# A change to a kernel

A Trainium2 kernel in Tile for eight cores. Each change is traced through the code before it is run; then its result is given, and at the end why.

## The inputs

From the reference program:

~~~python
D_MODEL = 1024
BATCH = 1
SEQ = 512
DEPTH = 1
EPS = 1e-6
CONV_WIDTH = D_MODEL
CONV_K = 3
GDN_HEADS = 8
GDN_DK = 128
GDN_DV = 128
GDN_CONV_K = 4
GDN_CHUNK = 64
GDN_QK = GDN_HEADS * GDN_DK
GDN_VW = GDN_HEADS * GDN_DV
D_FF = 256 * ((8 * D_MODEL // 3 + 255) // 256)
FFN_CONV_K = 3
IN_SPLITS = (CONV_WIDTH, CONV_WIDTH, CONV_WIDTH, GDN_QK, GDN_QK, GDN_VW, GDN_VW, GDN_HEADS, GDN_HEADS, D_MODEL, D_MODEL)
IN_WIDTH = sum(IN_SPLITS)
kernel_name = "hybrid_shortconv_gdn_gated_merge_convffn"
_drawn_inputs = setup_float32
def setup_float32(seed: int = 0) -> dict:
    key = jax.random.key(0)
    ks = jax.random.split(key, 16)
    f32 = jnp.float32
    nrm = lambda k, shape, scale: jax.random.normal(k, shape, f32) * scale
    x = jax.random.normal(ks[0], (BATCH, SEQ, D_MODEL), f32)
    norm_mix_g = 1.0 + nrm(ks[1], (DEPTH, D_MODEL), 0.02)
    w_in = nrm(ks[2], (DEPTH, D_MODEL, IN_WIDTH), D_MODEL ** -0.5)
    conv_a_w = nrm(ks[3], (DEPTH, CONV_K, CONV_WIDTH), CONV_K ** -0.5)
    gdn_conv_w = nrm(ks[4], (DEPTH, GDN_CONV_K, 2 * GDN_QK + GDN_VW), GDN_CONV_K ** -0.5)
    gdn_A_log = jnp.log(jax.random.uniform(ks[5], (DEPTH, GDN_HEADS), f32, 1.0, 16.0))
    dt = jnp.exp(jax.random.uniform(ks[6], (DEPTH, GDN_HEADS), f32, np.log(1e-3), np.log(1e-1)))
    gdn_dt_bias = dt + jnp.log(-jnp.expm1(-dt))
    gdn_norm_g = 1.0 + nrm(ks[7], (DEPTH, GDN_DV), 0.02)
    w_a_out = nrm(ks[8], (DEPTH, CONV_WIDTH, D_MODEL), CONV_WIDTH ** -0.5)
    w_b_out = nrm(ks[9], (DEPTH, GDN_VW, D_MODEL), GDN_VW ** -0.5)
    w_o = nrm(ks[10], (DEPTH, D_MODEL, D_MODEL), D_MODEL ** -0.5)
    norm_ffn_g = 1.0 + nrm(ks[11], (DEPTH, D_MODEL), 0.02)
    w_up = nrm(ks[12], (DEPTH, D_MODEL, 2 * D_FF), D_MODEL ** -0.5)
    ffn_conv_w = nrm(ks[13], (DEPTH, FFN_CONV_K, 2 * D_FF), FFN_CONV_K ** -0.5)
    w_down = nrm(ks[14], (DEPTH, D_FF, D_MODEL), D_FF ** -0.5)
    norm_final_g = 1.0 + nrm(ks[15], (D_MODEL,), 0.02)
    return {"x": x, "norm_mix_g": norm_mix_g, "w_in": w_in, "conv_a_w": conv_a_w,
            "gdn_conv_w": gdn_conv_w, "gdn_A_log": gdn_A_log, "gdn_dt_bias": gdn_dt_bias,
            "gdn_norm_g": gdn_norm_g, "w_a_out": w_a_out, "w_b_out": w_b_out, "w_o": w_o,
            "norm_ffn_g": norm_ffn_g, "w_up": w_up, "ffn_conv_w": ffn_conv_w, "w_down": w_down,
            "norm_final_g": norm_final_g}
def setup_float32(seed=0):
    import zlib
    import numpy as np
    out = dict(_drawn_inputs(seed))
    spreads = {}
    factors = {'gdn_norm_g': 8.0, 'norm_ffn_g': 4.185, 'norm_final_g': 2.856}
    for name, (base, spread) in spreads.items():
        noise = np.random.default_rng([zlib.crc32(name.encode()), seed]).standard_normal(out[name].shape)
        drawn = base * np.exp(spread * noise) if base else spread * noise
        out[name] = __import__('jax').numpy.asarray(drawn.astype(out[name].dtype))
    for name, factor in factors.items():
        out[name] = (out[name] * factor).astype(out[name].dtype)
    return out
def setup_inputs():
    return {k: jnp.asarray(v).astype(jnp.bfloat16) for k, v in setup_float32(0).items()}
~~~

## The kernel

This version passes the check below.

~~~python
import numpy as np
import ml_dtypes
import concourse.tile as tile
import concourse.bass as bass
from concourse import mybir
from concourse.libnrt import PhysicalAddress
from concourse.replica_groups import get_dma_mask_from_physical, logical_to_physical_core_id
BF = mybir.dt.bfloat16
F32 = mybir.dt.float32
AF = mybir.ActivationFunctionType
OP = mybir.AluOpType
GROUPS = [list(range(8))]
EPS = 1e-6
FF = 352
FT = ((0, 128), (128, 128), (256, 96))
def input_shard_spec():
    return {}
def _consts():
    i = np.arange(128)[:, None]
    j = np.arange(128)[None, :]
    def off(b, r):
        return ((i // (r * b) == j // (r * b)) & (i // b > j // b)).astype(np.float32)
    tri = (i <= j).astype(np.float32)
    posm = np.where(j < i, 0.0, 1e30)
    negm = np.where(j >= i, 0.0, -1e30)
    comb = (i % 64 == j % 64).astype(np.float32)
    parts = [off(1, 2), off(2, 4), off(8, 4), off(32, 4), tri, posm, negm, comb]
    return np.concatenate([p.astype(np.float32) for p in parts], axis=1).astype(ml_dtypes.bfloat16)
def kernel(tc, ins, outs):
    nc = tc.nc
    with tc.manual_schedule():
        _body(tc, nc, ins, outs)
def _body(tc, nc, ins, outs):
    V, S, P, T, Q = nc.vector, nc.scalar, nc.gpsimd, nc.tensor, nc.sync
    mm = T.matmul
    with tc.sbuf_pool(name="sb", bufs=1) as sb, tc.psum_pool(name="ps", bufs=8) as pp:
        def st(name, shape, dt=BF):
            return sb.tile(shape, dt, name=name)
        def t2k(name, shape, dt=F32):
            return sb.tile(shape, dt, name=name, tag="t2k", bufs=13)
        def t1k(name, shape, dt=BF):
            return sb.tile(shape, dt, name=name, tag="t1k", bufs=30)
        def bank(name, dt=F32):
            return pp.tile([128, 512 if dt == F32 else 1024], dt, name=name, tag="ps")
        def after(dma, dep):
            tc.add_manual_dep(dma.ins, dep.ins.name, mybir.DependencyInfo(mybir.DependencyClass.Sync, mybir.DependencyReason.DATA), reason="pace")
        blk = lambda t, b: t[:, b * 128:(b + 1) * 128]
        f4 = lambda t: t[:].rearrange("p b s -> p (b s)")
        v8 = lambda t: t.rearrange("p (s f) -> p s f", f=64)
        def bc(m):
            return m.unsqueeze(1).to_broadcast([128, 4, 128])
        S.preload_act_table_set("natural_log_exp_and_others")
        c_rest = nc.inline_tensor(_consts(), name="c_rest")
        x = ins["x"]
        xs = sb.tile([128, 4, 1024], BF, name="xs", tag="big8")
        for b in range(4):
            Q.dma_start(out=xs[:, b, :], in_=x[0, b * 128:(b + 1) * 128, :])
        prm0 = st("prm0", [8, 128])
        prm1 = st("prm1", [8, 128])
        S.dma_start(out=prm0[:], in_=ins["norm_mix_g"][0].rearrange("(k p) -> k p", p=128))
        S.dma_start(out=prm1[:], in_=ins["norm_ffn_g"][0].rearrange("(k p) -> k p", p=128))
        warm = t1k("warm", [128, 512])
        V.memset(warm[:], 0.0)
        ident = st("ident", [128, 128])
        P.memset(ident[:], 1.0)
        P.affine_select(ident[:], ident[:], [[-1, 128]], OP.is_equal, 0.0, base=0, channel_multiplier=1)
        onesb = st("onesb", [128, 128])
        V.memset(onesb[:], 1.0)
        epst = st("epst", [128, 1], F32)
        V.memset(epst[:], EPS)
        nhalf = st("nhalf", [128, 4], F32)
        V.memset(nhalf[:], -0.5)
        pads = {}
        for n in ("kp", "qp", "vp"):
            pads[n] = st(n, [128, 515])
            V.memset(pads[n][:, 0:3], 0.0)
        up_ = st("up_", [128, 514])
        V.memset(up_[:, 0:2], 0.0)
        pads["up_"] = up_
        pid = Q.partition_id()
        w_in = ins["w_in"][0].rearrange("(k p) c -> p k c", p=128)
        def load_w(name, col):
            t = t2k(name, [128, 8, 128], BF)
            Q.dma_start(out=t[:], in_=w_in[:, :, bass.ds(pid * 128 + col, 128)])
            return t
        wk = load_w("wk", 4096)
        wab = st("wab", [128, 8, 16])
        Q.dma_start(out=wab[:], in_=w_in[:, :, 7168:7184])
        wq = load_w("wq", 3072)
        cst = st("cst", [128, 8, 128])
        Q.dma_start(out=cst[:], in_=c_rest[:, :].rearrange("p (a b) -> p a b", b=128))
        m1, m2, m8, m32, tri, posm, negm, comb = [cst[:, a, :] for a in range(8)]
        wv = load_w("wv", 5120)
        wz = load_w("wz", 6144)
        wcg = load_w("wcg", 1024)
        wxv = load_w("wxv", 2048)
        wbg = load_w("wbg", 0)
        gng = st("gng", [128, 128])
        Q.dma_start(out=gng[:], in_=ins["gdn_norm_g"][0].partition_broadcast(128))
        wg = st("wg", [128, 8, 256])
        Q.dma_start(out=wg[:], in_=w_in[:, :, bass.ds(pid * 256 + 7184, 256)])
        pidp = P.partition_id()
        prm2 = st("prm2", [16, 128])
        P.memset(prm2[:], 0.0)
        prm3 = st("prm3", [18, 128])
        P.memset(prm3[:], 0.0)
        gcw = ins["gdn_conv_w"][0].rearrange("t (g c) -> t g c", c=1024)
        P.dma_start(out=prm2[0:12, :], in_=gcw[:, :, bass.ds(pidp * 128, 128)])
        P.dma_start(out=prm2[12:15, :], in_=ins["conv_a_w"][0][:, bass.ds(pidp * 128, 128)])
        alog = st("alog", [128, 1])
        dtb = st("dtb", [128, 1])
        P.dma_start(out=dtb[:], in_=ins["gdn_dt_bias"][0, bass.ds(pidp, 1)].partition_broadcast(128))
        P.dma_start(out=alog[:], in_=ins["gdn_A_log"][0, bass.ds(pidp, 1)].partition_broadcast(128))
        every = st("every", [128, 8, 512])
        P.memset(every[:], 0.0)
        xrow = st("xrow", [64, 1024])
        Q.dma_start(out=xrow[:], in_=x[0, bass.ds(pid * 64, 64), :])
        def load_sq(name, key):
            ts = []
            src = ins[key][0].rearrange("(k p) c -> p k c", p=128)
            for h in range(4):
                t = sb.tile([128, 2, 1024], BF, name=f"{name}{h}", tag="wbig", bufs=15)
                Q.dma_start(out=t[:], in_=src[:, 2 * h:2 * h + 2, :])
                ts += [t[:, 0, :], t[:, 1, :]]
            return ts
        wa = load_sq("wa", "w_a_out")
        wb = load_sq("wb", "w_b_out")
        wo = load_sq("wo", "w_o")
        wu = st("wu", [128, 8, 2 * FF])
        gfin = st("gfin", [128, 512])
        def load_wu(i, dep):
            wup = ins["w_up"][0].rearrange("(k p) c -> p k c", p=128)
            after(Q.dma_start(out=wu[:, :, i * FF:(i + 1) * FF], in_=wup[:, :, bass.ds(pid * FF + i * 2816, FF)]), dep)
            if i == 1:
                for h in range(2):
                    Q.dma_start(out=gfin[h * 64:(h + 1) * 64, :], in_=ins["norm_final_g"][h * 512:(h + 1) * 512].partition_broadcast(64))
        wd = {}
        wdn = ins["w_down"][0].rearrange("(r f) c -> f r c", f=FF)
        wd_list = [(t, h) for t in range(3) for h in range(4)]
        def load_wd(cnt, dep=None):
            for _ in range(cnt):
                t, h = wd_list.pop(0)
                o, n = FT[t]
                w_ = sb.tile([128, 2, 1024], BF, name=f"wd{t}_{h}", tag="wbig", bufs=15)
                d = Q.dma_start(out=w_[0:n], in_=wdn[o:o + n, 2 * h:2 * h + 2, :])
                if dep is not None:
                    after(d, dep)
                for a in range(2):
                    wd[t, 2 * h + a] = w_[0:n, a, :]
        load_wd(3)
        pw = bank("pw")
        def warm_pe(n):
            for _ in range(n):
                mm(pw[:], warm[:, 0:128], warm[:], start=True, stop=True)
        warm_pe(4)
        prmT0 = st("prmT0", [128, 8], F32)
        xT = sb.tile([128, 4, 8, 128], BF, name="xT", tag="bigx")
        ss = st("ss", [128, 4], F32)
        r = st("r", [128, 4], F32)
        rhi = st("rhi", [128, 4])
        rlo = st("rlo", [128, 4])
        junk = st("junk", [128, 1024])
        prmT2 = st("prmT2", [128, 15], F32)
        dg = st("dg", [128, 12, 128])
        KT, QT, VT, CT = (1, 4, 7, 10), (0, 3, 6, 9), (2, 5, 8, 11), (12, 13, 14)
        junk3 = st("junk3", [128, 1024])
        V.scalar_tensor_tensor(junk3[:], xs[:, 0, :], 1.0 / 1024, xs[:, 0, :], OP.mult, OP.mult, accum_out=ss[:, 0:1])
        for b in range(1, 4):
            S.activation(junk[:], xs[:, b, :], AF.Square, scale=1.0 / 32, accum_out=ss[:, b:b + 1])
        S.activation(r[:], ss[:], AF.Ln, bias=epst[:])
        S.activation(r[:], r[:], AF.Exp, scale=-0.5)
        eA = st("eA", [128, 1], F32)
        S.activation(eA[:], alog[:], AF.Exp)
        for b in range(4):
            pth = []
            for hf in range(2):
                if b >= 2 or hf == 0:
                    pt = bank(f"ptx{b}{hf}", BF)
                pth.append(pt)
                for k in range(4 * hf, 4 * hf + 4):
                    T.transpose(pt[:, k * 128:(k + 1) * 128], xs[:, b, k * 128:(k + 1) * 128], ident[:])
            if b == 0:
                p0 = bank("pt0", BF)
                T.transpose(p0[:, 0:8], prm0[:], ident[0:8, 0:8])
                V.tensor_copy(prmT0[:], p0[:, 0:8])
            for hf in range(2):
                k0 = 4 * hf
                if b == 3 and hf == 0:
                    V.tensor_copy(rhi[:], r[:])
                    V.tensor_tensor(rlo[:], r[:], rhi[:], OP.subtract)
                if b == 3 and hf == 1:
                    for k in range(4, 8):
                        S.mul(xT[:, b, k, :], pth[1][:, k * 128:(k + 1) * 128], prmT0[:, k:k + 1])
                else:
                    V.tensor_tensor(xT[:, b, k0:k0 + 4, :], pth[hf][:, k0 * 128:(k0 + 4) * 128].rearrange("p (k s) -> p k s", s=128), prmT0[:, k0:k0 + 4].unsqueeze(2).to_broadcast([128, 4, 128]), OP.mult)
            if b == 1:
                p2 = bank("pt2", BF)
                T.transpose(p2[:, 0:16], prm2[0:16, :], ident[0:16, 0:16])
                V.tensor_copy(prmT2[:], p2[:, 0:15])
        for a in KT:
            P.tensor_scalar(dg[:, a, :], ident[:], prmT2[:, a:a + 1], None, OP.mult)
        I4 = t1k("I4", [128, 4, 128])
        P.tensor_copy(I4[:], bc(ident[:]))
        pk = bank("pk")
        pab = bank("pab")
        pabv = pab[:, 0:64].rearrange("p (b c) -> p b c", c=16)
        prb = bank("prb")
        for b in range(4):
            if b == 3:
                for n in range(4):
                    mm(blk(prb, n), rhi[:, n:n + 1].to_broadcast([128, 128]), ident[:], start=True, stop=False)
                    mm(blk(prb, n), rlo[:, n:n + 1].to_broadcast([128, 128]), ident[:], start=False, stop=True)
            def k_mm():
                for k in range(8):
                    mm(blk(pk, b), wk[:, k, :], xT[:, b, k, :], start=(k == 0), stop=(k == 7))
            if b < 3:
                k_mm()
            for k in range(8):
                mm(pabv[:, b, :], xT[:, b, k, :], wab[:, k, :], start=(k == 0), stop=(k == 7))
            if b == 3:
                k_mm()
        rbc = st("rbc", [128, 512], F32)
        S.copy(rbc[:], prb[:])
        def scaled(dst, ps):
            V.tensor_tensor(pads[dst][:, 3:], ps[:], rbc[:], OP.mult)
        dtf = st("dtf", [128, 1], F32)
        V.tensor_copy(dtf[:], dtb[:])
        pidv = V.partition_id()
        ab = st("ab", [128, 2, 4], F32)
        for h in range(2):
            V.tensor_tensor(ab[:, h, :].unsqueeze(2), pabv[:, :, bass.ds(pidv + 8 * h, 1)], r[:].unsqueeze(2), OP.mult)
        za = st("za", [128, 4], F32)
        V.tensor_scalar(za[:], ab[:, 0, :], dtf[:], None, OP.add)
        scaled("kp", pk)
        aba = st("aba", [128, 4], F32)
        ea = st("ea", [128, 4], F32)
        la = st("la", [128, 4], F32)
        eb = st("eb", [128, 4], F32)
        S.activation(aba[:], za[:], AF.Abs)
        S.activation(ea[:], aba[:], AF.Exp, scale=-1.0)
        S.activation(eb[:], ab[:, 1, :], AF.Exp, scale=-1.0)
        S.activation(la[:], ea[:], AF.Ln, bias=1.0)
        S.preload_act_table_set("exp_and_others")
        for a in VT:
            V.tensor_scalar(dg[:, a, :], ident[:], prmT2[:, a:a + 1], None, OP.mult)
        sp = st("sp", [128, 4], F32)
        V.scalar_tensor_tensor(sp[:], za[:], 0.0, la[:], OP.max, OP.add)
        g = st("g", [128, 4], F32)
        V.tensor_scalar(g[:], sp[:], eA[:], -1.0, OP.mult, OP.mult)
        ghi = st("ghi", [128, 4])
        glo = st("glo", [128, 4])
        V.tensor_copy(ghi[:], g[:])
        V.tensor_tensor(glo[:], g[:], ghi[:], OP.subtract)
        beta = st("beta", [128, 4], F32)
        V.tensor_scalar(eb[:], eb[:], 1.0, None, OP.add)
        V.reciprocal(beta[:], eb[:])
        r2 = t2k("r2", [128, 512])
        P.tensor_tensor(r2[:], rbc[:], rbc[:], OP.mult)
        rcv = st("rcv", [128, 8, 64])
        rcg = st("rcg", [128, 8, 2, 64])
        orc = st("orc", [128, 8, 64])
        rb2 = st("rb2", [128, 8, 64], F32)
        arc = [st(f"ar{t}", [128, 8, 64]) for t in range(3)]
        hT = sb.tile([128, 8, 8, 64], BF, name="hT", tag="big8")
        shared = [rcv[:], rcg[:], orc[:], hT[:], rb2[:]] + [a[:] for a in arc] + [every[:]]
        with tc.collective(replica_groups=GROUPS, shared_outs=shared, sems=15) as cc:
            _main(locals())
class _NS:
    pass
def _main(env):
    e = _NS()
    e.__dict__.update(env)
    tc, nc, cc, bank, st, t1k, t2k, mm, blk, v8, f4, bc, load_wd = e.tc, e.nc, e.cc, e.bank, e.st, e.t1k, e.t2k, e.mm, e.blk, e.v8, e.f4, e.bc, e.load_wd
    V, S, P, T, Q = nc.vector, nc.scalar, nc.gpsimd, nc.tensor, nc.sync
    ident, onesb, rbc, r, r2, pads, dg, xT = e.ident, e.onesb, e.rbc, e.r, e.r2, e.pads, e.dg, e.xT
    rcv, rcg, orc, hT, rb2, arc, every = e.rcv, e.rcg, e.orc, e.hT, e.rb2, e.arc, e.every
    sems = list(cc.sems)
    def exchange(out, in_, **kw):
        s = sems.pop(0)
        inc = cc.remote_dma_broadcast_einops(out, in_, remote_sem=s, **kw)
        cc.wait_inc(s, inc, acquire=[out])
    A2A = "R p S f -> S p R f"
    box = {}
    def lazy(name, dt=F32):
        def f():
            if name not in box:
                box[name] = bank(name, dt)
            return box[name]
        return f
    pend = []
    def flush():
        while pend:
            pend.pop(0)()
    def proj_units(w, c0, psn, done):
        def u(k):
            def f():
                mm(lazy(psn)()[:], w[:, k, c0:c0 + 128], xT[:, :, k, :], start=(k == 0), stop=(k == 7))
                if k == 7:
                    pend.append(done)
            return f
        return [u(k) for k in range(8)]
    qT = st("qT", [128, 512])
    qsq = t1k("qsq", [128, 512])
    qd = st("qd", [128, 512])
    vs = st("vs", [128, 4, 128])
    vb = st("vb", [128, 4, 128])
    zs = t1k("zs", [128, 4, 128])
    zg = st("zg", [128, 4, 128])
    e2 = st("e2", [128, 4], F32)
    AT = st("AT", [128, 4, 128])
    kT = st("kT", [128, 512])
    DT = st("DT", [128, 4, 128])
    eGbc = st("eGbc", [128, 512])
    kbg = st("kbg", [128, 4, 128])
    kdec = st("kdec", [128, 4, 128])
    rkb = st("rkb", [128, 4], F32)
    kgs = st("kgs", [128, 4], F32)
    eG = st("eG", [128, 12], F32)
    pay = st("pay", [128, 8, 64])
    payg = st("payg", [128, 8, 2, 64])
    cg2 = t2k("cg2", [128, 512])
    bgt = t1k("bgt", [128, 512])
    xsT = t1k("xsT", [128, 512])
    prmT1 = st("prmT1", [128, 8], F32)
    prmT3 = st("prmT3", [128, 18], F32)
    cqs = [t1k(f"cq{j}", [128, 512]) for j in range(4)]
    def q_tap(j):
        def f():
            S.mul(cqs[j][:], pads["qp"][:, j:j + 512], e.prmT2[:, 3 * j:3 * j + 1])
            if j in (1, 3):
                P.tensor_tensor(cqs[j][:], cqs[j][:], cqs[j - 1][:], OP.add)
            if j == 3:
                P.tensor_tensor(cqs[3][:], cqs[3][:], cqs[1][:], OP.add)
        return f
    def q_done():
        S.activation(qT[:], cqs[3][:], AF.Silu)
        V.tensor_tensor(qsq[:], qT[:], qT[:], OP.mult)
        P.tensor_tensor(qd[:], qT[:], eGbc[:], OP.mult)
    def v_unit(b):
        def f():
            for j, a in enumerate(e.VT):
                mm(blk(lazy("cv")(), b), pads["vp"][:, j + b * 128:j + b * 128 + 128], dg[:, a, :], start=(j == 0), stop=(j == 3))
            if b == 3:
                S.activation(f4(vs), box["cv"][:], AF.Silu)
                for n in range(4):
                    P.tensor_scalar(vb[:, n, :], vs[:, n, :], rkb[:, n:n + 1], None, OP.mult)
        return f
    def z_unit(b, hf):
        def f():
            for k in range(4 * hf, 4 * hf + 4):
                mm(blk(lazy("pz")(), b), xT[:, b, k, :], e.wz[:, k, :], start=(k == 0), stop=(k == 7))
            if hf == 1 and b == 3:
                for n in range(4):
                    S.activation(zs[:, n, :], blk(box["pz"], n), AF.Silu, scale=r[:, n:n + 1])
                P.tensor_tensor(zg[:], zs[:], bc(e.gng[:]), OP.mult)
        return f
    kn = t1k("kn", [128, 4, 128])
    def kn_unit():
        pkn = bank("pkn", BF)
        for b in range(4):
            T.transpose(blk(pkn, b), blk(kT, b), ident[:])
        V.tensor_copy(f4(kn), pkn[:, 0:512])
        for b in range(4):
            P.tensor_scalar(kbg[:, b, :], kn[:, b, :], kgs[:, b:b + 1], None, OP.mult)
        for b in range(4):
            P.tensor_scalar(kdec[:, b, :], kn[:, b, :], eG[:, 8 + b:9 + b], None, OP.mult)
    def qq_unit():
        psq = bank("psq")
        for b in range(4):
            mm(psq[:, b:b + 1], blk(qsq, b), onesb[:, 0:1], start=True, stop=True)
        V.tensor_scalar(e2[:], psq[:, 0:4], EPS, EPS * 128.0, OP.add, OP.mult)
    def kq_unit():
        pkq = bank("pkq")
        for b in range(4):
            mm(blk(pkq, b), blk(kT, b), blk(qT, b), start=True, stop=True)
        V.tensor_tensor(f4(AT), pkq[:], f4(DT), OP.mult)
    def cg_done():
        V.tensor_tensor(cg2[:], box["pcg"][:], r2[:], OP.mult)
    ca = [t1k(f"ca{j}", [128, 512]) for j in range(3)]
    def xv_done():
        V.tensor_tensor(e.up_[:, 2:], box["pxv"][:], cg2[:], OP.mult)
    def ca_tap(j):
        def f():
            S.mul(ca[j][:], e.up_[:, j:j + 512], e.prmT2[:, 12 + j:13 + j])
            if j > 0:
                V.tensor_tensor(ca[j][:], ca[j][:], ca[j - 1][:], OP.add)
        return f
    def bg_done():
        V.tensor_tensor(bgt[:], box["pbg"][:], rbc[:], OP.mult)
        V.tensor_tensor(pay[:], v8(ca[2][:]), v8(bgt[:]), OP.mult)
        exchange(rcv[:], pay[:], rearrange=A2A)
    def g_done(i):
        def f():
            gx = t2k(f"gx{i}", [128, 512])
            V.tensor_tensor(gx[:], box[f"pg{i}"][:], rbc[:], OP.mult)
            th = S.activation(payg[:, :, i, :], v8(gx[:]), AF.Tanh, scale=0.5)
            if i == 1:
                e.load_wu(1, th)
                exchange(rcg[:].rearrange("p r a f -> p r (a f)"), payg[:].rearrange("p s a f -> p s (a f)"), rearrange=A2A)
        return f
    def misc_unit():
        pt = bank("pt3", BF)
        T.transpose(pt[:, 0:18], e.prm3[:], ident[0:18, 0:18])
        T.transpose(pt[:, 64:72], e.prm1[:], ident[0:8, 0:8])
        def done():
            V.tensor_copy(prmT3[:], pt[:, 0:18])
            V.tensor_copy(prmT1[:], pt[:, 64:72])
        pend.append(done)
    def xs_unit():
        pxs = bank("pxs", BF)
        for k in range(8):
            T.transpose(pxs[:, k * 64:(k + 1) * 64], e.xrow[:, k * 128:(k + 1) * 128], ident[0:64, 0:64])
        pend.append(lambda: V.tensor_copy(xsT[:], pxs[:, 0:512]))
    first = []
    def mix_mm(ps, w, rhs, ms, ks, start, stop):
        for m in ms:
            for k in ks:
                i = mm(ps[:, (m % 4) * 64:(m % 4 + 1) * 64], w[k][:, m * 128:(m + 1) * 128], rhs(k), start=(start and k == ks[0] and m == ms[0]), stop=(stop and k == ks[-1] and m == ms[-1]))
                first.append(i)
    K8 = list(range(8))
    v42 = lambda t: t.rearrange("p (r t f) -> p r t f", t=2, f=64)
    t1 = t2k("t1", [128, 512])
    def ya_unit(h, j):
        def f():
            ps = lazy(f"pya{h}")()
            m = 4 * h + j
            for k in K8:
                mm(ps[:, j * 64:(j + 1) * 64], e.wa[k][:, m * 128:(m + 1) * 128], rcv[:, k, :], start=(k == 0), stop=(k == 7))
            if j == 3:
                c = slice(h * 256, h * 256 + 256)
                V.scalar_tensor_tensor(v42(t1[:, c]), rcg[:, 2 * h:2 * h + 2], 1.0, v42(ps[:, 0:256]), OP.add, OP.mult)
        return f
    def fl(f):
        def g():
            flush()
            f()
        return g
    units = []
    units += proj_units(e.wq, 0, "pq", lambda: e.scaled("qp", box["pq"]))
    units += proj_units(e.wv, 0, "pv", lambda: e.scaled("vp", box["pv"]))
    units += proj_units(e.wcg, 0, "pcg", cg_done)
    units += proj_units(e.wxv, 0, "pxv", xv_done)
    units += [kn_unit]
    units += [fl(v_unit(b)) for b in range(4)]
    units += [z_unit(b, h) for b in range(4) for h in range(2)]
    units += [qq_unit, kq_unit]
    units += proj_units(e.wbg, 0, "pbg", bg_done)
    units += proj_units(e.wg, 0, "pg0", g_done(0))
    units += proj_units(e.wg, 128, "pg1", g_done(1))
    units += [misc_unit, xs_unit]
    units += [ya_unit(h, j) for h in range(2) for j in range(4)]
    units = units[::-1]
    def fill(n):
        while n > 0 and units:
            units.pop()()
            n -= 1
    fill(3)
    pck = bank("pck")
    for j, a in enumerate(e.KT):
        mm(pck[:], dg[:, a, :], pads["kp"][:, j:j + 512], start=(j == 0), stop=(j == 3))
    thk = t1k("thk", [128, 512])
    S.activation(thk[:], pck[:], AF.Tanh, scale=0.5)
    V.scalar_tensor_tensor(kT[:], thk[:], 1.0, pck[:], OP.add, OP.mult)
    fill(3)
    ghi, glo = e.ghi, e.glo
    pG = bank("pG")
    for i, gg in enumerate((ghi, glo)):
        mm(pG[:, 0:4], e.tri, gg[:], start=(i == 0), stop=(i == 1))
    for i, gg in enumerate((ghi, glo)):
        mm(pG[:, 4:8], onesb[:], gg[:], start=(i == 0), stop=(i == 1))
    pGb = bank("pGb")
    for b in range(4):
        for i, gg in enumerate((ghi, glo)):
            mm(blk(pGb, b), gg[:, b:b + 1].to_broadcast([128, 128]), e.tri, start=(i == 0), stop=(i == 1))
    G = st("G", [128, 8], F32)
    V.tensor_copy(G[:], pG[:, 0:8])
    dd = t2k("dd", [128, 4, 128])
    dt_ = t2k("dt_", [128, 4, 128])
    pGbv = pGb[:].rearrange("p (b s) -> p b s", b=4)
    gd = st("gd", [128, 4], F32)
    ksq = t1k("ksq", [128, 512])
    for b in range(4):
        V.scalar_tensor_tensor(dd[:, b, :], pGbv[:, b, :], G[:, b:b + 1], e.posm, OP.subtract, OP.max)
        if b == 1:
            V.tensor_tensor(ksq[:], kT[:], kT[:], OP.mult)
    V.tensor_tensor(gd[:], G[:, 4:8], G[:, 0:4], OP.subtract)
    D = t1k("D", [128, 4, 128])
    S.activation(D[:], dd[:], AF.Exp, scale=-1.0)
    S.activation(eGbc[:], pGb[:], AF.Exp)
    S.activation(eG[:, 0:8], G[:], AF.Exp)
    S.activation(eG[:, 8:12], gd[:], AF.Exp)
    fill(3)
    pkk = bank("pkk")
    for b in range(4):
        mm(blk(pkk, b), blk(kT, b), blk(kT, b), start=True, stop=True)
    pss = bank("pss")
    for b in range(4):
        mm(pss[:, b:b + 1], ksq[:, b * 128:(b + 1) * 128], onesb[:, 0:1], start=True, stop=True)
    sse = st("sse", [128, 4], F32)
    V.tensor_scalar(sse[:], pss[:, 0:4], 4.0 * EPS, None, OP.add)
    rk2 = st("rk2", [128, 4], F32)
    V.reciprocal(rk2[:], sse[:])
    rk = st("rk", [128, 4], F32)
    cneg = st("cneg", [128, 4], F32)
    V.scalar_tensor_tensor(cneg[:], rk2[:], -1.0, e.beta[:], OP.mult, OP.mult)
    L = t1k("L", [128, 4, 128])
    for b in range(4):
        V.scalar_tensor_tensor(L[:, b, :], blk(pkk, b), cneg[:, b:b + 1], D[:, b, :], OP.mult, OP.mult)
    Lf = [t1k(f"Lf{a}", [128, 4, 128]) for a in range(4)]
    V.tensor_tensor(Lf[0][:], L[:], bc(e.m1), OP.mult)
    flush()
    P.tensor_tensor(rk[:], sse[:], e.nhalf[:], OP.pow)
    P.tensor_tensor(Lf[2][:], L[:], bc(e.m8), OP.mult)
    P.tensor_tensor(Lf[3][:], L[:], bc(e.m32), OP.mult)
    fill(12)
    I4 = e.I4
    pV = bank("pV")
    mm(pV[:], ident[:], f4(I4), start=True, stop=False)
    for b in range(4):
        mm(blk(pV, b), Lf[0][:, b, :], ident[:], start=False, stop=(b == 3))
    Vm = t1k("Vm0", [128, 4, 128])
    S.copy(f4(Vm), pV[:])
    q_tap(0)()
    q_tap(1)()
    V.tensor_tensor(Lf[1][:], L[:], bc(e.m2), OP.mult)
    Tm = t1k("Tm0", [128, 4, 128])
    V.tensor_tensor(Tm[:], Lf[0][:], I4[:], OP.add)
    V.scalar_tensor_tensor(kgs[:], cneg[:], -1.0, eG[:, 0:4], OP.mult, OP.mult)
    V.tensor_tensor(rkb[:], rk[:], e.beta[:], OP.mult)
    flush()
    fcw = e.ins["ffn_conv_w"][0]
    for ro, co in ((0, 0), (9, 2816)):
        P.dma_start(out=e.prm3[ro:ro + 6, :], in_=fcw[:, bass.ds(e.pidp * FF + co, 256)].rearrange("t (j c) -> t j c", c=128))
        P.dma_start(out=e.prm3[ro + 6:ro + 9, 0:96], in_=fcw[:, bass.ds(e.pidp * FF + co + 256, 96)])
    for rd in range(3):
        Lo = Lf[rd + 1]
        fill(4)
        pK = bank(f"pK{rd}")
        pN = bank(f"pN{rd}")
        for b in range(4):
            mm(blk(pK, b), Lo[:, b, :], Vm[:, b, :], start=True, stop=True)
        for b in range(4):
            mm(blk(pN, b), Vm[:, b, :], Lo[:, b, :], start=True, stop=True)
        K_ = t1k(f"K{rd}", [128, 4, 128])
        N_ = t1k(f"N{rd}", [128, 4, 128])
        V.tensor_copy(f4(K_), pK[:])
        S.copy(f4(N_), pN[:])
        flush()
        if rd == 0:
            q_tap(2)()
        if rd == 1:
            ca_tap(0)()
        fill(3)
        pY = bank(f"pY{rd}")
        pZ = bank(f"pZ{rd}")
        mm(pZ[:], ident[:], f4(I4), start=True, stop=False)
        for b in range(4):
            mm(blk(pY, b), K_[:, b, :], Tm[:, b, :], start=True, stop=True)
        for b in range(4):
            mm(blk(pZ, b), N_[:, b, :], K_[:, b, :], start=False, stop=(b == 3))
        Y_ = t1k(f"Y{rd}", [128, 4, 128])
        Z_ = t1k(f"Z{rd}", [128, 4, 128])
        V.tensor_tensor(f4(Y_), pY[:], f4(Tm), OP.add)
        S.copy(f4(Z_), pZ[:])
        flush()
        if rd == 0:
            for b in range(4):
                V.scalar_tensor_tensor(dt_[:, b, :], pGbv[:, b, :], G[:, b:b + 1], e.negm, OP.subtract, OP.min)
            S.activation(DT[:], dt_[:], AF.Exp)
            q_tap(3)()
        if rd == 1:
            ca_tap(1)()
        fill(3)
        pV = bank(f"pVn{rd}")
        for b in range(4):
            mm(blk(pV, b), Y_[:, b, :], Z_[:, b, :], start=True, stop=True)
        Vm = t1k(f"Vm{rd + 1}", [128, 4, 128])
        V.tensor_copy(f4(Vm), pV[:])
        if rd < 2:
            pT = bank(f"pTn{rd}")
            for b in range(4):
                mm(blk(pT, b), Z_[:, b, :], Y_[:, b, :], start=True, stop=True)
            Tm = t1k(f"Tm{rd + 1}", [128, 4, 128])
            S.copy(f4(Tm), pT[:])
            flush()
            if rd == 0:
                S.preload_act_table_set("silu_and_others")
            if rd == 1:
                q_done()
                ca_tap(2)()
    fill(4)
    pW = bank("pW")
    for b in range(4):
        mm(blk(pW, b), Vm[:, b, :], kbg[:, b, :], start=True, stop=True)
    pU = bank("pU")
    for b in range(4):
        mm(blk(pU, b), Vm[:, b, :], vb[:, b, :], start=True, stop=True)
    W_ = t1k("W_", [128, 4, 128])
    S.copy(f4(W_), pW[:])
    U_ = t1k("U_", [128, 4, 128])
    V.tensor_copy(f4(U_), pU[:])
    fill(4)
    pS = bank("pS0")
    mm(pS[:, 0:128], kdec[:, 0, :], U_[:, 0, :], start=True, stop=True)
    pM = bank("pM")
    for n in (1, 2):
        mm(blk(pM, n), W_[:, n, :], kdec[:, n, :], start=True, stop=True)
    pR = bank("pR")
    for b in range(4):
        mm(blk(pR, b), W_[:, b, :], AT[:, b, :], start=True, stop=True)
    Sst = [None, t1k("S1", [128, 128])]
    V.tensor_copy(Sst[1][:], pS[:, 0:128])
    MT = t1k("MT", [128, 4, 128])
    for n in (1, 2):
        V.scalar_tensor_tensor(MT[:, n, :], ident[:], eG[:, 4 + n:5 + n], blk(pM, n), OP.mult, OP.subtract)
    RT = t1k("RT", [128, 512])
    V.tensor_tensor(RT[:], qd[:], pR[:], OP.subtract)
    flush()
    oT = t1k("oT", [128, 512])
    of = t1k("of", [128, 4, 128])
    so = st("so", [128, 4], F32)
    fo = st("fo", [128, 4], F32)
    junk2 = st("junk2", [128, 128])
    def o_block(b):
        pO = bank(f"pO{b}")
        mm(pO[:, 0:128], AT[:, b, :], U_[:, b, :], start=True, stop=(b == 0))
        if b > 0:
            mm(pO[:, 0:128], blk(RT, b), Sst[b][:], start=False, stop=True)
        S.activation(junk2[:], pO[:, 0:128], AF.Square, scale=128.0 ** -0.5, accum_out=so[:, b:b + 1])
        P.tensor_tensor(fo[:, b:b + 1], so[:, b:b + 1], e2[:, b:b + 1], OP.add)
        P.tensor_tensor(fo[:, b:b + 1], fo[:, b:b + 1], e.nhalf[:, 0:1], OP.pow)
        return pO
    def o_fin(b, pO):
        V.scalar_tensor_tensor(of[:, b, :], pO[:, 0:128], fo[:, b:b + 1], zg[:, b, :], OP.mult, OP.mult)
    fill(2)
    prev = o_block(0)
    for n in (1, 2):
        fill(2)
        pS = bank(f"pS{n}")
        mm(pS[:, 0:128], kdec[:, n, :], U_[:, n, :], start=True, stop=False)
        mm(pS[:, 0:128], MT[:, n, :], Sst[n][:], start=False, stop=True)
        s_ = t1k(f"S{n + 1}", [128, 128])
        V.tensor_copy(s_[:], pS[:, 0:128])
        Sst.append(s_)
        fill(1)
        nxt = o_block(n)
        o_fin(n - 1, prev)
        prev = nxt
    fill(2)
    nxt = o_block(3)
    o_fin(2, prev)
    fill(2)
    poT = bank("poT", BF)
    for b in range(3):
        T.transpose(blk(poT, b), of[:, b, :], ident[:])
    o_fin(3, nxt)
    fill(4)
    T.transpose(blk(poT, 3), of[:, 3, :], ident[:])
    oc = V.tensor_copy(oT[:], poT[:, 0:512])
    flush()
    e.load_wu(0, oc)
    exchange(orc[:], v8(oT[:]), rearrange=A2A)
    fill(1000)
    flush()
    wu = e.wu
    t2 = t2k("t2", [128, 512])
    mix = t1k("mix", [128, 8, 64])
    mixf = mix[:].rearrange("p k f -> p (k f)")
    for h in range(2):
        c = slice(h * 256, h * 256 + 256)
        pyb = bank(f"pyb{h}")
        mix_mm(pyb, e.wb, lambda k: orc[:, k, :], range(4 * h, 4 * h + 4), K8, True, True)
        V.scalar_tensor_tensor(v42(t2[:, c]), rcg[:, 4 + 2 * h:6 + 2 * h], 1.0, v42(pyb[:, 0:256]), OP.add, OP.mult)
        V.tensor_tensor(mixf[:, c], t2[:, c], t1[:, c], OP.add)
    po = [bank(f"po{h}") for h in range(4)]
    for h in range(4):
        mix_mm(po[h], e.wo, lambda k: mix[:, k, :], range(2 * h, 2 * h + 2), K8[0:4], True, False)
    x1 = t2k("x1", [128, 8, 64])
    x1f = x1[:].rearrange("p k f -> p (k f)")
    x1b = st("x1b", [128, 8, 64])
    hx = t1k("hx", [128, 8, 64])
    sq1 = t1k("sq1", [128, 8, 64])
    S.preload_act_table_set("natural_log_exp_and_others")
    for h in range(4):
        c = slice(h * 128, h * 128 + 128)
        k2 = slice(2 * h, 2 * h + 2)
        mix_mm(po[h], e.wo, lambda k: mix[:, k, :], range(2 * h, 2 * h + 2), K8[4:8], False, True)
        o_ = (h % 2) * 128
        V.scalar_tensor_tensor(x1f[:, c], po[h][:, o_:o_ + 128], 0.5, xsT[:, c], OP.mult, OP.add)
        V.tensor_tensor(hx[:, k2], x1[:, k2], prmT1[:, k2].unsqueeze(2).to_broadcast([128, 2, 64]), OP.mult)
        exchange(hT[:, k2], hx[:, k2], repeat="R p k f -> S p k R f")
        S.activation(sq1[:].rearrange("p k f -> p (k f)")[:, c], x1f[:, c], AF.Square, scale=1.0 / 32)
    V.tensor_copy(x1b[:], x1[:])
    pw = bank("pw2")
    def warm_pe(n):
        for _ in range(n):
            mm(pw[:], e.junk[:, 0:128], e.junk[:, 0:512], start=True, stop=True)
    warm_pe(2)
    pn = bank("pn")
    for k in range(8):
        mm(pn[:, 0:64], onesb[:], sq1[:, k, :], start=(k == 0), stop=(k == 7))
    rn = st("rn", [128, 64], F32)
    S.activation(rn[:], pn[:, 0:64], AF.Ln, bias=e.epst[:])
    xi = S.activation(rn[:], rn[:], AF.Exp, scale=-0.5)
    exchange(rb2[:], rn[:], repeat="R p f -> S p R f")
    S.preload_act_table_set("silu_and_others")
    warm_pe(3)
    load_wd(5, xi)
    rb2f = rb2[:].rearrange("p r f -> p (r f)")
    hv = lambda k: hT[:, k].rearrange("p r f -> p (r f)")
    cw = lambda i, t, j: prmT3[:, 9 * i + (2 * j + t if t < 2 else 6 + j):9 * i + (2 * j + t if t < 2 else 6 + j) + 1]
    def up_mm(ps, i, t, ks):
        o, n = FT[t]
        return [mm(ps[0:n, :], wu[:, k, i * FF + o:i * FF + o + n], hv(k), start=(k == 0), stop=(k == 7)) for k in ks][0]
    def evac(ps, i, t):
        n = FT[t][1]
        s_ = t1k(f"e{i}{t}", [128, 512])
        V.tensor_tensor(s_[0:n, :], ps[0:n, :], rb2f[0:n, :], OP.mult)
        return s_
    XT = [(i, t) for t in range(3) for i in range(2)]
    Y0, Y1, Y2, SG, E_ = {}, {}, {}, {}, {}
    def act_taps(q):
        i, t = XT[q]
        n = FT[t][1]
        Y0[q] = t1k(f"y0_{q}", [128, 512])
        S.mul(Y0[q][0:n, :], E_[q][0:n, :], cw(i, t, 2)[0:n])
        Y1[q] = t1k(f"y1_{q}", [128, 512])
        if q < 3:
            S.mul(Y1[q][0:n, 1:], E_[q][0:n, 0:511], cw(i, t, 1)[0:n])
            Y2[q] = t1k(f"y2_{q}", [128, 512])
            P.tensor_scalar(Y2[q][0:n, 2:], E_[q][0:n, 0:510], cw(i, t, 0)[0:n], None, OP.mult)
    def dve_taps(q):
        i, t = XT[q]
        n = FT[t][1]
        if q >= 3:
            V.tensor_scalar(Y1[q][0:n, 1:], E_[q][0:n, 0:511], cw(i, t, 1)[0:n], None, OP.mult)
            V.scalar_tensor_tensor(Y1[q][0:n, 2:], E_[q][0:n, 0:510], cw(i, t, 0)[0:n], Y1[q][0:n, 2:], OP.mult, OP.add)
    def join(q):
        i, t = XT[q]
        n = FT[t][1]
        y = Y0[q]
        if q < 3:
            V.tensor_tensor(y[0:n, 2:], y[0:n, 2:], Y2[q][0:n, 2:], OP.add)
        V.tensor_tensor(y[0:n, 1:], y[0:n, 1:], Y1[q][0:n, 1:], OP.add)
        if i == 0:
            SG[t] = t1k(f"sg{t}", [128, 512])
            S.activation(SG[t][0:n, :], y[0:n, :], AF.Silu)
        else:
            ac = t1k(f"ac{t}", [128, 512])
            op = (P if t == 1 else V).tensor_tensor(ac[0:n, :], SG[t][0:n, :], y[0:n, :], OP.mult)
            exchange(arc[t][0:n], v8(ac[0:n, :]), rearrange=A2A)
            return op
    pu = {}
    for q, (i, t) in enumerate(XT):
        if q == 0:
            pu[0], pu[1] = bank("pu0"), bank("pu1")
            for a in range(2):
                up_mm(pu[0], 0, 0, K8[2 * a:2 * a + 2])
                up_mm(pu[1], 1, 0, K8[2 * a:2 * a + 2])
            up_mm(pu[0], 0, 0, K8[4:8])
        elif q == 1:
            up_mm(pu[1], 1, 0, K8[4:8])
        else:
            pu[q] = bank(f"pu{q}")
            up_mm(pu[q], i, t, K8)
        E_[q] = evac(pu[q], i, t)
        act_taps(q)
        if q in (1, 2, 3):
            op = join(q - 1)
            if q == 2:
                load_wd(2, op)
        dve_taps(q)
        if q >= 3:
            op = join(q)
            if q == 3:
                load_wd(2, op)
    pd = bank("pd")
    for k in range(4):
        for h in range(2):
            mm(pd[h * 64:(h + 1) * 64, k * 128:(k + 1) * 128], x1b[:, h * 4 + k, :], ident[:], start=(k == 0), stop=False)
    for t, (o, n) in enumerate(FT):
        for R in range(8):
            for h in range(2):
                mm(pd[h * 64:(h + 1) * 64, :], arc[t][0:n, R, :], e.wd[t, R][:, h * 512:(h + 1) * 512], start=False, stop=(t == 2 and R == 7))
    S.preload_act_table_set("natural_log_exp_and_others")
    combf = st("combf", [128, 128], F32)
    V.tensor_copy(combf[:], e.comb)
    sf = st("sf", [128, 1], F32)
    S.activation(e.junk[:, 0:512], pd[:], AF.Square, scale=1.0 / 32, accum_out=sf[:])
    psf = bank("psf")
    mm(psf[:, 0:1], combf[:], sf[:], start=True, stop=True)
    rf = st("rf", [128, 1], F32)
    S.activation(rf[:], psf[:, 0:1], AF.Ln, bias=e.epst[:])
    S.activation(rf[:], rf[:], AF.Exp, scale=-0.5)
    fin = t1k("fin", [128, 512])
    for c in range(2):
        cs_ = slice(c * 256, c * 256 + 256)
        V.scalar_tensor_tensor(fin[:, cs_], pd[:, cs_], rf[:], e.gfin[:, cs_], OP.mult, OP.mult)
    pieces = [(slice(h * 64, h * 64 + 64), slice(c * 256, c * 256 + 256)) for c in range(2) for h in range(2)]
    fs = [sems.pop(0) for _ in pieces]
    for arm in tc.SwitchCoreId([mybir.EngineType.Pool]):
        rank = arm.logical % 8
        phys0 = logical_to_physical_core_id(arm.logical - rank, arm.node_id_4, trn_type="TRN2")
        own = logical_to_physical_core_id(arm.logical, arm.node_id_4, trn_type="TRN2")
        pa = PhysicalAddress.from_phys(phys0, node_id=arm.node_id_4)
        for f, (ps_, cs_) in zip(fs, pieces):
            cc.remote_dma(every[ps_, rank, cs_], fin[ps_, cs_], remote_sem=f, pid=pa.pnc, routing_id=pa.rid, dma_engine_mask=get_dma_mask_from_physical(own, phys0))
        if rank == 0:
            tot = 0
            for q in range(8):
                pq = logical_to_physical_core_id(arm.logical + q, arm.node_id_4, trn_type="TRN2")
                tot += bin(get_dma_mask_from_physical(pq, phys0)).count("1")
            for f, (ps_, cs_) in zip(fs, pieces):
                cc.wait_inc(f, tot, acquire=[every[ps_, :, cs_]])
    ov = e.outs[0][0].rearrange("(r s) (h f) -> h s r f", s=64, h=2)
    for a, (ps_, cs_) in enumerate(pieces):
        Q.dma_start(out=ov[a % 2][:, :, cs_], in_=every[ps_, :, cs_])
~~~

## The check

Each version is built for the chip and then run in the instruction-level simulator with its race detector on. The run must end, and the outputs must be finite and agree with the reference within bounds. A version can fail by a data race, a semaphore race, a deadlock, NaN or inf, wrong values, a read of memory that it has not written, or a refusal by the build. The simulator fills memory that was never written with NaN and refuses most reads of bytes that still belong to an earlier tile. Tile gives a tile its slot at its first write; tiles of one tag take their slots in the order in which the code first writes them, while other ready work may be reordered; a deadlock over slots is found when the kernel is built.

## Change 1, to the kernel above

~~~diff
--- before.py
+++ after.py
@@ -332,38 +332,39 @@
             if j == 3:
                 P.tensor_tensor(cqs[3][:], cqs[3][:], cqs[1][:], OP.add)
         return f
-    def q_done():
+    def q_silu():
         S.activation(qT[:], cqs[3][:], AF.Silu)
+        P.tensor_tensor(qd[:], qT[:], eGbc[:], OP.mult)
+    def qsq_op():
         V.tensor_tensor(qsq[:], qT[:], qT[:], OP.mult)
-        P.tensor_tensor(qd[:], qT[:], eGbc[:], OP.mult)
+    def vs_op():
+        S.activation(f4(vs), box["cv"][:], AF.Silu)
+        for n in range(4):
+            P.tensor_scalar(vb[:, n, :], vs[:, n, :], rkb[:, n:n + 1], None, OP.mult)
+    def zs_op():
+        for n in range(4):
+            S.activation(zs[:, n, :], blk(box["pz"], n), AF.Silu, scale=r[:, n:n + 1])
+        P.tensor_tensor(zg[:], zs[:], bc(e.gng[:]), OP.mult)
     def v_unit(b):
         def f():
             for j, a in enumerate(e.VT):
                 mm(blk(lazy("cv")(), b), pads["vp"][:, j + b * 128:j + b * 128 + 128], dg[:, a, :], start=(j == 0), stop=(j == 3))
-            if b == 3:
-                S.activation(f4(vs), box["cv"][:], AF.Silu)
-                for n in range(4):
-                    P.tensor_scalar(vb[:, n, :], vs[:, n, :], rkb[:, n:n + 1], None, OP.mult)
         return f
     def z_unit(b, hf):
         def f():
             for k in range(4 * hf, 4 * hf + 4):
                 mm(blk(lazy("pz")(), b), xT[:, b, k, :], e.wz[:, k, :], start=(k == 0), stop=(k == 7))
-            if hf == 1 and b == 3:
-                for n in range(4):
-                    S.activation(zs[:, n, :], blk(box["pz"], n), AF.Silu, scale=r[:, n:n + 1])
-                P.tensor_tensor(zg[:], zs[:], bc(e.gng[:]), OP.mult)
         return f
-    kn = t1k("kn", [128, 4, 128])
     def kn_unit():
-        pkn = bank("pkn", BF)
+        pkn = box["pkn"] = bank("pkn", BF)
         for b in range(4):
             T.transpose(blk(pkn, b), blk(kT, b), ident[:])
-        V.tensor_copy(f4(kn), pkn[:, 0:512])
-        for b in range(4):
-            P.tensor_scalar(kbg[:, b, :], kn[:, b, :], kgs[:, b:b + 1], None, OP.mult)
-        for b in range(4):
-            P.tensor_scalar(kdec[:, b, :], kn[:, b, :], eG[:, 8 + b:9 + b], None, OP.mult)
+    def kn_kbg():
+        for b in range(4):
+            V.tensor_scalar(kbg[:, b, :], blk(box["pkn"], b), kgs[:, b:b + 1], None, OP.mult)
+    def kn_kdec():
+        for b in range(4):
+            V.tensor_scalar(kdec[:, b, :], blk(box["pkn"], b), eG[:, 8 + b:9 + b], None, OP.mult)
     def qq_unit():
         psq = bank("psq")
         for b in range(4):
@@ -439,9 +440,9 @@
     units += proj_units(e.wq, 0, "pq", lambda: e.scaled("qp", box["pq"]))
     units += proj_units(e.wv, 0, "pv", lambda: e.scaled("vp", box["pv"]))
     units += proj_units(e.wcg, 0, "pcg", cg_done)
-    units += proj_units(e.wxv, 0, "pxv", xv_done)
     units += [kn_unit]
     units += [fl(v_unit(b)) for b in range(4)]
+    units += proj_units(e.wxv, 0, "pxv", xv_done)
     units += [z_unit(b, h) for b in range(4) for h in range(2)]
     units += [qq_unit, kq_unit]
     units += proj_units(e.wbg, 0, "pbg", bg_done)
@@ -461,7 +462,7 @@
     thk = t1k("thk", [128, 512])
     S.activation(thk[:], pck[:], AF.Tanh, scale=0.5)
     V.scalar_tensor_tensor(kT[:], thk[:], 1.0, pck[:], OP.add, OP.mult)
-    fill(3)
+    fill(2)
     ghi, glo = e.ghi, e.glo
     pG = bank("pG")
     for i, gg in enumerate((ghi, glo)):
@@ -493,6 +494,7 @@
     pkk = bank("pkk")
     for b in range(4):
         mm(blk(pkk, b), blk(kT, b), blk(kT, b), start=True, stop=True)
+    fill(1)
     pss = bank("pss")
     for b in range(4):
         mm(pss[:, b:b + 1], ksq[:, b * 128:(b + 1) * 128], onesb[:, 0:1], start=True, stop=True)
@@ -508,11 +510,11 @@
         V.scalar_tensor_tensor(L[:, b, :], blk(pkk, b), cneg[:, b:b + 1], D[:, b, :], OP.mult, OP.mult)
     Lf = [t1k(f"Lf{a}", [128, 4, 128]) for a in range(4)]
     V.tensor_tensor(Lf[0][:], L[:], bc(e.m1), OP.mult)
-    flush()
     P.tensor_tensor(rk[:], sse[:], e.nhalf[:], OP.pow)
     P.tensor_tensor(Lf[2][:], L[:], bc(e.m8), OP.mult)
     P.tensor_tensor(Lf[3][:], L[:], bc(e.m32), OP.mult)
-    fill(12)
+    flush()
+    fill(9)
     I4 = e.I4
     pV = bank("pV")
     mm(pV[:], ident[:], f4(I4), start=True, stop=False)
@@ -520,21 +522,34 @@
         mm(blk(pV, b), Lf[0][:, b, :], ident[:], start=False, stop=(b == 3))
     Vm = t1k("Vm0", [128, 4, 128])
     S.copy(f4(Vm), pV[:])
-    q_tap(0)()
-    q_tap(1)()
     V.tensor_tensor(Lf[1][:], L[:], bc(e.m2), OP.mult)
     Tm = t1k("Tm0", [128, 4, 128])
     V.tensor_tensor(Tm[:], Lf[0][:], I4[:], OP.add)
     V.scalar_tensor_tensor(kgs[:], cneg[:], -1.0, eG[:, 0:4], OP.mult, OP.mult)
     V.tensor_tensor(rkb[:], rk[:], e.beta[:], OP.mult)
-    flush()
-    fcw = e.ins["ffn_conv_w"][0]
-    for ro, co in ((0, 0), (9, 2816)):
-        P.dma_start(out=e.prm3[ro:ro + 6, :], in_=fcw[:, bass.ds(e.pidp * FF + co, 256)].rearrange("t (j c) -> t j c", c=128))
-        P.dma_start(out=e.prm3[ro + 6:ro + 9, 0:96], in_=fcw[:, bass.ds(e.pidp * FF + co + 256, 96)])
+    def dt_part(b0):
+        def f():
+            for b in (b0, b0 + 1):
+                V.scalar_tensor_tensor(dt_[:, b, :], pGbv[:, b, :], G[:, b:b + 1], e.negm, OP.subtract, OP.min)
+        return f
+    def dt_exp():
+        S.activation(DT[:], dt_[:], AF.Exp)
+        S.preload_act_table_set("silu_and_others")
+    def prm_dma():
+        fcw = e.ins["ffn_conv_w"][0]
+        for ro, co in ((0, 0), (9, 2816)):
+            P.dma_start(out=e.prm3[ro:ro + 6, :], in_=fcw[:, bass.ds(e.pidp * FF + co, 256)].rearrange("t (j c) -> t j c", c=128))
+            P.dma_start(out=e.prm3[ro + 6:ro + 9, 0:96], in_=fcw[:, bass.ds(e.pidp * FF + co + 256, 96)])
+    side_v = {"K0": [dt_part(0)], "Y0": [dt_part(2)], "V1": [], "K1": [kn_kbg], "Y1": [kn_kdec], "V2": [], "K2": [qsq_op], "Y2": [], "V3": []}
+    side_s = {"V0": [q_tap(0)], "N0": [q_tap(1)], "Z0": [dt_exp], "T0": [], "N1": [q_tap(2)], "Z1": [q_tap(3)], "T1": [vs_op], "N2": [q_silu], "Z2": [zs_op]}
+    def side(key):
+        for t in (side_s, side_v):
+            for f in t.get(key, ()):
+                f()
+    side("V0")
     for rd in range(3):
         Lo = Lf[rd + 1]
-        fill(4)
+        fill(3)
         pK = bank(f"pK{rd}")
         pN = bank(f"pN{rd}")
         for b in range(4):
@@ -544,12 +559,9 @@
         K_ = t1k(f"K{rd}", [128, 4, 128])
         N_ = t1k(f"N{rd}", [128, 4, 128])
         V.tensor_copy(f4(K_), pK[:])
+        side(f"K{rd}")
         S.copy(f4(N_), pN[:])
-        flush()
-        if rd == 0:
-            q_tap(2)()
-        if rd == 1:
-            ca_tap(0)()
+        side(f"N{rd}")
         fill(3)
         pY = bank(f"pY{rd}")
         pZ = bank(f"pZ{rd}")
@@ -561,15 +573,9 @@
         Y_ = t1k(f"Y{rd}", [128, 4, 128])
         Z_ = t1k(f"Z{rd}", [128, 4, 128])
         V.tensor_tensor(f4(Y_), pY[:], f4(Tm), OP.add)
+        side(f"Y{rd}")
         S.copy(f4(Z_), pZ[:])
-        flush()
-        if rd == 0:
-            for b in range(4):
-                V.scalar_tensor_tensor(dt_[:, b, :], pGbv[:, b, :], G[:, b:b + 1], e.negm, OP.subtract, OP.min)
-            S.activation(DT[:], dt_[:], AF.Exp)
-            q_tap(3)()
-        if rd == 1:
-            ca_tap(1)()
+        side(f"Z{rd}")
         fill(3)
         pV = bank(f"pVn{rd}")
         for b in range(4):
@@ -582,13 +588,11 @@
                 mm(blk(pT, b), Z_[:, b, :], Y_[:, b, :], start=True, stop=True)
             Tm = t1k(f"Tm{rd + 1}", [128, 4, 128])
             S.copy(f4(Tm), pT[:])
-            flush()
-            if rd == 0:
-                S.preload_act_table_set("silu_and_others")
-            if rd == 1:
-                q_done()
-                ca_tap(2)()
-    fill(4)
+            side(f"T{rd}")
+        flush()
+        if rd == 0:
+            prm_dma()
+    fill(3)
     pW = bank("pW")
     for b in range(4):
         mm(blk(pW, b), Vm[:, b, :], kbg[:, b, :], start=True, stop=True)
@@ -599,7 +603,9 @@
     S.copy(f4(W_), pW[:])
     U_ = t1k("U_", [128, 4, 128])
     V.tensor_copy(f4(U_), pU[:])
-    fill(4)
+    for j in range(3):
+        ca_tap(j)()
+    fill(3)
     pS = bank("pS0")
     mm(pS[:, 0:128], kdec[:, 0, :], U_[:, 0, :], start=True, stop=True)
     pM = bank("pM")
@@ -615,7 +621,6 @@
         V.scalar_tensor_tensor(MT[:, n, :], ident[:], eG[:, 4 + n:5 + n], blk(pM, n), OP.mult, OP.subtract)
     RT = t1k("RT", [128, 512])
     V.tensor_tensor(RT[:], qd[:], pR[:], OP.subtract)
-    flush()
     oT = t1k("oT", [128, 512])
     of = t1k("of", [128, 4, 128])
     so = st("so", [128, 4], F32)
@@ -627,12 +632,11 @@
         if b > 0:
             mm(pO[:, 0:128], blk(RT, b), Sst[b][:], start=False, stop=True)
         S.activation(junk2[:], pO[:, 0:128], AF.Square, scale=128.0 ** -0.5, accum_out=so[:, b:b + 1])
-        P.tensor_tensor(fo[:, b:b + 1], so[:, b:b + 1], e2[:, b:b + 1], OP.add)
-        P.tensor_tensor(fo[:, b:b + 1], fo[:, b:b + 1], e.nhalf[:, 0:1], OP.pow)
+        V.tensor_scalar(fo[:, b:b + 1], so[:, b:b + 1], e2[:, b:b + 1], -0.5, OP.add, OP.pow)
         return pO
     def o_fin(b, pO):
         V.scalar_tensor_tensor(of[:, b, :], pO[:, 0:128], fo[:, b:b + 1], zg[:, b, :], OP.mult, OP.mult)
-    fill(2)
+    fill(1)
     prev = o_block(0)
     for n in (1, 2):
         fill(2)
@@ -642,24 +646,25 @@
         s_ = t1k(f"S{n + 1}", [128, 128])
         V.tensor_copy(s_[:], pS[:, 0:128])
         Sst.append(s_)
-        fill(1)
-        nxt = o_block(n)
         o_fin(n - 1, prev)
-        prev = nxt
-    fill(2)
+        fill(2)
+        prev = o_block(n)
+    fill(1)
     nxt = o_block(3)
     o_fin(2, prev)
+    poT = bank("poT", BF)
     fill(2)
-    poT = bank("poT", BF)
     for b in range(3):
         T.transpose(blk(poT, b), of[:, b, :], ident[:])
     o_fin(3, nxt)
-    fill(4)
+    fill(3)
     T.transpose(blk(poT, 3), of[:, 3, :], ident[:])
     oc = V.tensor_copy(oT[:], poT[:, 0:512])
+    exchange(orc[:], v8(oT[:]), rearrange=A2A)
     flush()
     e.load_wu(0, oc)
-    exchange(orc[:], v8(oT[:]), rearrange=A2A)
+    fill(16)
+    flush()
     fill(1000)
     flush()
     wu = e.wu
~~~

### Trace

1. Hunks in order.
 - `q_done` splits into `q_silu` (writes qT, qd) and `qsq_op` (reads qT, writes qsq).
 - `vs_op` and `zs_op` leave `v_unit`/`z_unit`; they read PSUM tiles `cv` and `pz`.
 - `kn` is dropped from tag t1k; `pkn` stays in PSUM, read on VectorE by `kn_kbg` and `kn_kdec`.
 - The wxv projection moves behind the v units.
 - Fill counts change: 3 to 2, a new `fill(1)`, 12 to 9, three `fill(3)` per round.
 - `dt_part`, `dt_exp`, `prm_dma` and the `side` tables replace inline calls; flushes move.
 - The `ca_tap` calls move after `U_`; `fo` becomes one VectorE op; o_block/o_fin order and the tail fills change, with the orc exchange before the flush and a new `fill(16)`.

2. Unit numbering after the change: wq 0-7, wv 8-15, wcg 16-23, kn 24, v 25-28, wxv 29-36, z 37-44, qq 45, kq 46, wbg 47-54, wg0 55-62, wg1 63-70, misc 71, xs 72, ya 73-80. Total 81.

3. Fills by hand. `fill(3)` gives 0-2, `fill(2)` 3-4, the untouched `fill(3)` before `pkk` 5-7, `fill(1)` 8, `fill(9)` 9-17. Round 0 takes 18-26, round 1 takes 27-35, round 2 takes 36-44, three at a time.

4. Is qp ready for `q_tap(0)`? Unit 7 pends `scaled("qp")`, and the `flush()` before `fill(9)` writes it. `side("V0")` follows. Closed. Unit 15 pends `scaled("vp")` and unit 23 pends `cg_done`; both run in the `flush()` inside `fl` at unit 25, before that v unit's matmul. Closed.

5. Does holding PSUM tiles exhaust eight banks? In code order, pGb, pv and pcg are held at the start of round 0, and pK0/pN0 make five. pY0/pZ0 also make five, then `dt_part(2)` ends pGb. In round 1 pkn, cv and pxv plus pK1/pN1 make five; `kn_kdec` at Y1 ends pkn and `vs_op` at T1 ends cv. No count reaches eight. No slot deadlock shows here.

6. Are the pkn reads legal and ordered? `kn_kbg` reads a bf16 PSUM tile on VectorE and writes SBUF, and the Trainium skill's PSUM page allows VectorE reads of any dtype at element alignment. `kgs` is written before round 0, and `eG[:, 8:12]` earlier still. Closed. `vs_op` at T1 follows unit 28, which is run in the first fill of round 1, and `rkb` is written before round 0. Closed.

7. Who writes qT before `qsq_op` reads it? The tables hold `"K2": [qsq_op]` in `side_v` and `"N2": [q_silu]` in `side_s`. The loop body reads:
 `V.tensor_copy(f4(K_), pK[:])`
 `side(f"K{rd}")`
 `S.copy(f4(N_), pN[:])`
 `side(f"N{rd}")`
At rd = 2, `side("K2")` issues `V.tensor_tensor(qsq[:], qT[:], qT[:], OP.mult)`. Only afterwards does `side("N2")` issue `S.activation(qT[:], cqs[3][:], AF.Silu)`.

8. Could another line have written qT earlier? `qT = st("qT", [128, 512])` only declares it, with no memset. The sole write is in `q_silu`, called only from N2. Since `side` visits one key at a time, scanning `side_s` before `side_v` does not help: K2 has no entry in `side_s`. The dependency recorded is a write after a read, so the later activation cannot feed the earlier product. The read meets a tile with no first write on every core. This is a certain fault.

9. Is pz complete for `zs_op`? At `side("Z2")` round 2 has run two fills, 36-38 and 39-41. Unit 37 is z(0,0), 38 z(0,1), 39 z(1,0), 40 z(1,1), 41 z(2,0). So block 2 holds only k = 0..3, and block 3 has no matmul at all. `zs_op` loops `for n in range(4)` and reads `blk(box["pz"], n)`. The n = 3 columns 384-511 are unwritten under this tile; units 42-44 come in the fill after Z2. A second certain fault of the same kind, later in the code.

10. Are the conv taps fed? Unit 36 pends `xv_done`, the flush at the end of round 2 writes `up_`, and the `ca_tap` calls come after `U_`. Closed. The new `V.tensor_scalar(fo..., e2..., -0.5, OP.add, OP.pow)` has one [128,1] fp32 pointer scalar and one immediate, with SBUF operands; `e2` comes from unit 45, run before pW. No missing write there.

11. Tail fills: 45-47, 48-50, 51, then 52-53, 54-55, 56-57, 58-59, 60, 61-62, 63-65. The orc exchange is followed by a `flush()` that runs `bg_done` and `g_done(0)`. Then `fill(16)` drains 66-80, all fifteen left. Unit 70 only pends `g_done(1)`, whose body exchanges rcg. Units 76 and 80 are `ya_unit(.,3)` and read `rcg[:, 2 * h:2 * h + 2]`; the ya units are not wrapped by `fl`. The flush comes after the fill, so rcg is read before its exchange is issued or waited for. This is a third fault, much later.

12. Ranking. The qT read at K2 is met first in the code, is independent of timing, and concerns a tile with no bytes written under its name. The pz read follows within the same round and the rcg read at the tail. NaN in qsq would only be the consequence if the unwritten read were let through. The forecast is a refused read of unwritten memory, starting with `qsq_op`.

Verdict before the run: it reads memory that it has not written, or goes out of bounds (chance of passing: 2 in 100).

### Result

The version read memory that it had not written, or went out of bounds.

~~~text
concourse.bass_interp.WorkerFailure: Worker process crashed during simulation: 1 (exit code 1), 2 (exit code 1), 3 (exit code 1), 4 (exit code 1), 5 (exit code 1), 6 (exit code 1), 7 (exit code 1), 8 (exit code 1)
Worker 1 raised RuntimeError: Attempt to read data for sbuf tensor qT_413 (id: 86) accessed memory that's uninitialized
(The other workers' errors are in this exception's `raised`, and on stderr.)
~~~

## Why change 1 failed

Another version passed the same check. Against the failing version:

~~~diff
--- before.py
+++ after.py
@@ -429,7 +429,7 @@
                 mm(ps[:, j * 64:(j + 1) * 64], e.wa[k][:, m * 128:(m + 1) * 128], rcv[:, k, :], start=(k == 0), stop=(k == 7))
             if j == 3:
                 c = slice(h * 256, h * 256 + 256)
-                V.scalar_tensor_tensor(v42(t1[:, c]), rcg[:, 2 * h:2 * h + 2], 1.0, v42(ps[:, 0:256]), OP.add, OP.mult)
+                pend.append(lambda: V.scalar_tensor_tensor(v42(t1[:, c]), rcg[:, 2 * h:2 * h + 2], 1.0, v42(ps[:, 0:256]), OP.add, OP.mult))
         return f
     def fl(f):
         def g():
@@ -448,7 +448,7 @@
     units += proj_units(e.wbg, 0, "pbg", bg_done)
     units += proj_units(e.wg, 0, "pg0", g_done(0))
     units += proj_units(e.wg, 128, "pg1", g_done(1))
-    units += [misc_unit, xs_unit]
+    units += [misc_unit, xs_unit, flush]
     units += [ya_unit(h, j) for h in range(2) for j in range(4)]
     units = units[::-1]
     def fill(n):
@@ -540,8 +540,8 @@
         for ro, co in ((0, 0), (9, 2816)):
             P.dma_start(out=e.prm3[ro:ro + 6, :], in_=fcw[:, bass.ds(e.pidp * FF + co, 256)].rearrange("t (j c) -> t j c", c=128))
             P.dma_start(out=e.prm3[ro + 6:ro + 9, 0:96], in_=fcw[:, bass.ds(e.pidp * FF + co + 256, 96)])
-    side_v = {"K0": [dt_part(0)], "Y0": [dt_part(2)], "V1": [], "K1": [kn_kbg], "Y1": [kn_kdec], "V2": [], "K2": [qsq_op], "Y2": [], "V3": []}
-    side_s = {"V0": [q_tap(0)], "N0": [q_tap(1)], "Z0": [dt_exp], "T0": [], "N1": [q_tap(2)], "Z1": [q_tap(3)], "T1": [vs_op], "N2": [q_silu], "Z2": [zs_op]}
+    side_v = {"K0": [dt_part(0)], "Y0": [dt_part(2)], "V1": [], "K1": [kn_kbg], "Y1": [kn_kdec], "V2": [], "K2": [], "Y2": [qsq_op], "V3": []}
+    side_s = {"V0": [q_tap(0)], "N0": [q_tap(1)], "Z0": [dt_exp], "T0": [], "N1": [q_tap(2)], "Z1": [q_tap(3)], "T1": [vs_op], "N2": [q_silu], "Z2": []}
     def side(key):
         for t in (side_s, side_v):
             for f in t.get(key, ()):
@@ -601,6 +601,7 @@
         mm(blk(pU, b), Vm[:, b, :], vb[:, b, :], start=True, stop=True)
     W_ = t1k("W_", [128, 4, 128])
     S.copy(f4(W_), pW[:])
+    zs_op()
     U_ = t1k("U_", [128, 4, 128])
     V.tensor_copy(f4(U_), pU[:])
     for j in range(3):
@@ -632,7 +633,8 @@
         if b > 0:
             mm(pO[:, 0:128], blk(RT, b), Sst[b][:], start=False, stop=True)
         S.activation(junk2[:], pO[:, 0:128], AF.Square, scale=128.0 ** -0.5, accum_out=so[:, b:b + 1])
-        V.tensor_scalar(fo[:, b:b + 1], so[:, b:b + 1], e2[:, b:b + 1], -0.5, OP.add, OP.pow)
+        P.tensor_tensor(fo[:, b:b + 1], so[:, b:b + 1], e2[:, b:b + 1], OP.add)
+        P.tensor_tensor(fo[:, b:b + 1], fo[:, b:b + 1], e.nhalf[:, 0:1], OP.pow)
         return pO
     def o_fin(b, pO):
         V.scalar_tensor_tensor(of[:, b, :], pO[:, 0:128], fo[:, b:b + 1], zg[:, b, :], OP.mult, OP.mult)
~~~

The message names `qT`, read before any write. `qT = st("qT", [128, 512])` only declares the tile; its sole writer is `S.activation(qT[:], cqs[3][:], AF.Silu)` in `q_silu`, tabled as `"N2": [q_silu]`. Its reader `V.tensor_tensor(qsq[:], qT[:], qT[:], OP.mult)` is tabled as `"K2": [qsq_op]`. In each round `side(f"K{rd}")` stands before `side(f"N{rd}")`, so at rd = 2 the product is traced first. Dependencies follow the traced order: the later activation waits for the read instead of feeding it. The message names no instruction; `qsq_op` is the reader, since it is the only read of `qT` that the code issues before that write: the `qd` product in `q_silu` and `kq_unit` (unit 46) both come after it. This comes from the message: here the read of uninitialised bytes is refused.

The repair empties K2 and sets `"Y2": [qsq_op]`; `side(f"Y{rd}")` follows `side(f"N{rd}")`, so the value exists. That cures the order.

A chip would be harmed (not run): `qsq` feeds `psq`, then `e2` and `fo`, so the query norm would come from whatever bytes SBUF held.

The trace in hindsight. Steps 7 and 8 decided it: K2 is issued before N2, and only N2 writes `qT`.

The counts of step 5 hold. `kn_unit` (24) and the first `cv` unit (25) run in the third fill of round 0, after `dt_part(2)` has ended pGb, so pkn and cv do not add to the two fives of that round.

The result leaves the `pz` and `rcg` faults of steps 9 and 11 untested; the passing version changes both.

To carry over. When inline calls are moved into tables run at named points, list for every moved read the point that writes its operand and compare the two points in the order the loop visits them, together with the fill count reached there.
